# A change to a kernel

A Trainium2 kernel in Tile. Each change is traced through the code before it is run; then its result is given, and at the end why.

## The inputs

From the reference program:

~~~python
D_MODEL = 1024
BATCH = 1
SEQ = 2048
DEPTH = 2
DEC_BATCH = 1
DEC_SEQ = 32
PAST_LEN = 4096
CHUNK = 64
N_A_LAYERS = DEPTH // 2
N_B_LAYERS = DEPTH - N_A_LAYERS
A_HEADS = 8
A_DK = 128
A_DV = 128
A_QK = A_HEADS * A_DK
A_VW = A_HEADS * A_DV
CONV_W = 4
CONV_DIM = 2 * A_QK + A_VW
A_IN = CONV_DIM + A_VW + 2 * A_HEADS
B_Q_HEADS = 16
B_KV_HEADS = 4
B_GROUP = B_Q_HEADS // B_KV_HEADS
B_HD = 64
B_QW = B_Q_HEADS * B_HD
B_KVW = B_KV_HEADS * B_HD
B_IN = 2 * B_QW
WINDOW = 128
WINDOW_CHUNKS = WINDOW // CHUNK
ROPE_DIMS = B_HD // 4
ROPE_THETA = 500000.0
DN_ALPHA = (2 * DEPTH) ** 0.25
DN_BETA = (8 * DEPTH) ** -0.25
LN_EPS = 1e-5
RMS_EPS = 1e-6
kernel_name = 'yoco_gdn_swa_sink_stream_step'
_drawn_inputs = setup_inputs
def setup_inputs(seed: int = 0) -> dict:
    key = jax.random.key(seed)
    ks = jax.random.split(key, 24)
    def nrm(k, shape, scale):
        return jax.random.normal(k, shape, jnp.float32) * scale
    cache_rows = min(WINDOW, PAST_LEN)
    dt = jnp.exp(jax.random.uniform(ks[9], (N_A_LAYERS, A_HEADS), jnp.float32,
                                    minval=math.log(1e-3), maxval=math.log(1e-1)))
    return {
        'x_prompt': nrm(ks[0], (BATCH, SEQ, D_MODEL), 1.0),
        'x_sample': nrm(ks[1], (DEC_BATCH, DEC_SEQ, D_MODEL), 1.0),
        'state_delta': nrm(ks[2], (N_A_LAYERS, DEC_BATCH, A_HEADS, A_DK, A_DV), A_DK ** -0.5),
        'state_conv': nrm(ks[3], (N_A_LAYERS, DEC_BATCH, CONV_W - 1, CONV_DIM), 1.0),
        'cache_k': nrm(ks[4], (DEC_BATCH, cache_rows, B_KV_HEADS, B_HD), 1.0),
        'cache_v': nrm(ks[5], (DEC_BATCH, cache_rows, B_KV_HEADS, B_HD), 1.0),
        'a_w_in': nrm(ks[6], (N_A_LAYERS, D_MODEL, A_IN), D_MODEL ** -0.5),
        'a_conv_w': nrm(ks[7], (N_A_LAYERS, CONV_W, CONV_DIM), CONV_W ** -0.5),
        'a_log': jnp.log(jax.random.uniform(ks[8], (N_A_LAYERS, A_HEADS), jnp.float32, minval=1.0, maxval=16.0)),
        'a_dt_bias': dt + jnp.log(-jnp.expm1(-dt)),
        'a_norm_w': 1.0 + nrm(ks[10], (N_A_LAYERS, A_DV), 0.02),
        'a_w_out': nrm(ks[11], (N_A_LAYERS, A_VW, D_MODEL), (A_VW ** -0.5) * DN_BETA),
        'a_ln_g': 1.0 + nrm(ks[12], (N_A_LAYERS, D_MODEL), 0.02),
        'a_ln_b': nrm(ks[13], (N_A_LAYERS, D_MODEL), 0.02),
        'b_w_kv': nrm(ks[14], (D_MODEL, 2 * B_KVW), D_MODEL ** -0.5),
        'b_w_in': nrm(ks[15], (N_B_LAYERS, D_MODEL, B_IN), D_MODEL ** -0.5),
        'b_sinks': nrm(ks[16], (N_B_LAYERS, B_Q_HEADS), 0.5),
        'b_w_out': nrm(ks[17], (N_B_LAYERS, B_QW, D_MODEL), (B_QW ** -0.5) * DN_BETA),
        'b_ln_g': 1.0 + nrm(ks[18], (N_B_LAYERS, D_MODEL), 0.02),
        'b_ln_b': nrm(ks[19], (N_B_LAYERS, D_MODEL), 0.02),
    }
def setup_inputs(seed=0):
    import zlib
    import numpy as np
    out = dict(_drawn_inputs(seed))
    spreads = {}
    factors = {'a_norm_w': 8.0,
     'a_ln_g': 2.879,
     'a_ln_b': 2.677,
     'b_sinks': 64.0,
     'b_ln_g': 8.416,
     'b_ln_b': 8.252}
    for name, (base, spread) in spreads.items():
        noise = np.random.default_rng([zlib.crc32(name.encode()), seed]).standard_normal(out[name].shape)
        drawn = base * np.exp(spread * noise) if base else spread * noise
        out[name] = __import__('jax').numpy.asarray(drawn.astype(out[name].dtype))
    for name, factor in factors.items():
        out[name] = (out[name] * factor).astype(out[name].dtype)
    return out
~~~

## The kernel

This version passes the check below. Parts that the changes do not touch are left out, as marked.

~~~python
import itertools
import math
import types
from contextlib import ExitStack
import numpy as np
import concourse.bass as bass
import concourse.tile as tile
from concourse import mybir
F32 = mybir.dt.float32
F32R = mybir.dt.float32r
I32 = mybir.dt.int32
AF = mybir.ActivationFunctionType
# ... lines 13 to 17 left out
D = 1024
NP = 2048
NS = 32
NT = NP + NS
TB = 416
NB = NT // TB
KC = D // 128
# ... lines 25 to 29 left out
NTT = 17
def new_pool(tc, es, name, bufs=1, space=None, side=None):
    kw = {"reuse_waits": "tile"}
    if side is not None:
        kw["side"] = side
    if space is not None:
        kw["space"] = space
    return es.enter_context(tc.tile_pool(name=name, bufs=bufs, **kw))
# ... lines 38 to 72 left out
class P1:
    FREE = 15
    def __init__(self, tc, left, right, mid, I, O, T, G):
        self.tc, self.nc, self.I, self.O, self.T, self.G = tc, tc.nc, I, O, T, G
# ... lines 77 to 80 left out
        self.resr = new_pool(tc, right, "p1_resr", 1, side="right")
        self.big = new_pool(tc, mid, "p1_big", 2, side="right")
        self.one = one = new_pool(tc, mid, "p1_one", 1, side="right")
        self.ppr = new_pool(tc, right, "p1_psr", 4, PSUM, side="right")
        self.pt = new_pool(tc, mid, "p1_pt", 2, PSUM, side="right")
        self.turn = 0
# ... lines 87 to 118 left out
    def ps(self):
        self.turn += 1
        return (self.ppl if self.turn % 3 == 0 else self.ppr).tile([128, 512], F32, tag="ps", name="ps")
    def qkv(self):
        nc, I, T, G, big, one = self.nc, self.I, self.T, self.G, self.big, self.one
# ... lines 124 to 216 left out
    def ordered(self, R, parts):
        nc, I = self.nc, self.I
# ... lines 219 to 221 left out
        for i in range(self.FREE + 1, 24):
            c = self.conv(i - 1, R, parts)
            nxt = self.row(i)
            following = split_fetched(nc, self.wp, raw, nc.gpsimd)
# ... lines 226 to 239 left out
            R, w = nxt, following
# ... lines 241 to 531 left out
class Delta:
# ... lines 533 to 535 left out
    BUFS = 2
    SPLIT = 25, 23
    ORDER = """
# ... lines 539 to 542 left out
        at0+2 o1+0 y1+1 ks0+1 e0+1 U32+1 ks1+1 Lk+3 v2+1 v3+1 GA2+1 gth+0 sq1+0 Lv0+2 Lv1+2 WL+1 X+0
        Lz1+0 Lq0+3 ta1+1 v4+1 gz1+0 GA0+2 u1+1 e1+1 R+0 gz2+0
"""
    def __init__(self, tc, es, I, O, T, G):
        self.nc, self.I, self.O, self.T, self.G = tc.nc, I, O, T, G
        nc = tc.nc
        R = "right"
        self.one = one = new_pool(tc, es, "d_one", 1, side=R)
        self.two = new_pool(tc, es, "d_two", 2, side=R)
        self.four = new_pool(tc, es, "d_four", 4, side=R)
        self.sml = new_pool(tc, es, "d_sml", 1, side=R)
        self.keep = self.two
# ... lines 555 to 576 left out
    def load(self, ch, name, halves=(0, 1)):
# ... lines 578 to 588 left out
        elif name == "E":
            ch.E = self.two.tile([128, 8, 128], F32, tag="E", name="E")
# ... lines 591 to 617 left out
    def weighted(self, ch, q):
        n, hs = ch.n, self.heads(q)
        if "npr" not in ch.__dict__:
            ch.npr = self.two.tile([128, 8, 128], F32, tag="npr", name="npr")
# ... lines 622 to 631 left out
    def turned(self, ch):
        n = ch.n
        ch.L = self.two.tile([128, 32, 32], F32, tag="L", name="L")
# ... lines 635 to 723 left out
        at = self.four.tile([128, 4, 128], F32, tag="at", name="at")
# ... lines 725 to 742 left out
    def changed(self, ch, q):
        n, vp = ch.n, ch.__dict__.pop(f"vp{q}")
        vs = self.two.tile([128, 4, 128], F32, tag="vs", name="vs")
# ... lines 746 to 758 left out
    def output(self, ch, q):
        n, op = ch.n, ch.__dict__.pop(f"op{q}")
        if "o" not in ch.__dict__:
            ch.o = self.two.tile([128, 8, 128], F32, tag="o", name="o", bufs=1)
            ch.X = self.two.tile([128, 8], F32, tag="Xo", name="Xo")
# ... lines 764 to 784 left out
    def root(self, ch):
        ch.r = self.two.tile([128, 8], F32, tag="ro_y", name="ro_y")
# ... lines 787 to 803 left out
    def steps(self):
        D = Delta
# ... lines 806 to 815 left out
        for q in range(2):
            two = {"G": self.blocks, "N": self.weighted, "gq": self.pairs, "at": self.inside, "ks": self.recall,
# ... lines 818 to 820 left out
            for name, f in two.items():
# ... lines 822 to 843 left out
        return not (ch.pool is not None and (name in self.INVERT or name in self.HELD))
    def run(self, chunks, S, gate, second, side, done):
        order = [(t[:t.index("+")], int(t[t.index("+") + 1:])) for t in self.ORDER.split()]
        steps, last = self.steps(), len(chunks) - 1
# ... lines 848 to 900 left out
class Ahead(Delta):
    BUFS = 1
    def __init__(self, tc, es, left, I, O, T, G):
        self.nc, self.I, self.O, self.T, self.G = tc.nc, I, O, T, G
        self.keep = new_pool(tc, left, "a_keep", 2, side="left")
        self.one = new_pool(tc, es, "a_one", 1, side="right")
        self.two = self.sml = self.one
        self.four = new_pool(tc, es, "a_four", 2, side="right")
        self.pa = new_pool(tc, es, "a_pa", 2, PSUM, side="right")
# ... lines 910 to 915 left out
            self.load(own, "k")
            tmp.k = own.k
            tmps.append(tmp)
        yield
        for name in ("gb", "q"):
            self.load(chunks[0], name)
        for ch, tmp in zip(chunks, tmps):
            self.load(tmp, "E")
            yield
            yield
            yield
            for q in range(2):
                self.blocks(tmp, q)
                self.weighted(tmp, q)
                yield
            self.gather(tmp)
            self.unit(tmp)
            yield
            self.turned(tmp)
            yield
            for _ in self.chain(tmp, self.nc.vector, 0, 31, "tm"):
                yield
                yield
            ch.Tt, ch.ready = tmp.Tt, True
def split_out_weights(nc, room, src, kept):
    for k in range(kept.shape[1]):
        for c in (slice(0, D // 2), slice(D // 2, D)):
            pool, tag = room.parts
            t = pool.tile([128, 3, D // 2], F32R, tag=tag, name="wo_parts")
            raw = t[:, 0].bitcast(F32)
            nc.sync.dma_start(raw, src[k][:, c])
            nc.scalar.copy(t[:, 1], raw)
            nc.gpsimd.tensor_tensor(out=t[:, 2], in0=raw, in1=t[:, 1], op=ALU.subtract)
            nc.sync.dma_start(kept[:, k, :, c].rearrange("a p d -> p a d"), t[:, 1:3].bitcast(F32))
            yield
def load_whole_weights(nc, pool, kept):
    hi, lo = (pool.tile([128, KC, D], F32R, tag=n, name=n) for n in ("wo_hi", "wo_lo"))
    yield hi, lo
    for k in range(KC):
        nc.scalar.dma_start(hi[:, k, :].bitcast(F32), kept[0, k])
        yield
        nc.scalar.dma_start(lo[:, k, :].bitcast(F32), kept[1, k])
        yield
def ln_tables(queue, pool, g, b):
    gt = pool.tile([128, D], F32, tag="ln_g", name="ln_g")
    bt = pool.tile([128, D], F32, tag="ln_b", name="ln_b")
    queue.dma_start(gt[:], g.partition_broadcast(128))
    queue.dma_start(bt[:], b.partition_broadcast(128))
    return gt, bt
def low_part(ghi, glo, n):
    return ghi[:, :, n:2 * n] if n <= 64 else glo[:, :, :n]
def out_products(nc, ps, ghi, glo, w, k, n):
    a, z = k == 0, k == KC - 1
    hi, lo = w
    if n <= 64:
        nc.tensor.matmul(ps[:2 * n], ghi[:, k, :2 * n], hi, start=a, stop=z, skip_group_check=True)
        nc.tensor.matmul(ps[:n], ghi[:, k, :n], lo, start=False, stop=z, skip_group_check=True)
        return
    nc.tensor.matmul(ps[:n], ghi[:, k, :n], hi, start=a, stop=False)
    nc.tensor.matmul(ps[:n], ghi[:, k, :n], lo, start=False, stop=False)
    nc.tensor.matmul(ps[:n], glo[:, k, :n], hi, start=False, stop=z)
def add_products(nc, r, glo, ps, cs, n):
    V = nc.vector
    V.scalar_tensor_tensor(out=r[:n, cs], in0=r[:n, cs], scalar=ALPHA, in1=ps[:n], op0=ALU.mult, op1=ALU.add)
    if n <= 64:
        second = glo[:].bitcast(F32).rearrange("p k t -> p (k t)")[:n, cs]
        nc.scalar.copy(second, ps[n:2 * n])
        V.tensor_tensor(out=r[:n, cs], in0=r[:n, cs], in1=second, op=ALU.add)
class OutNorm:
    def __init__(self, tc, es, name, side, I, pre, banks, kept):
        self.nc = nc = tc.nc
        self.one = new_pool(tc, es, name + "_one", 1, side=side)
        self.two = new_pool(tc, es, name + "_two", 2, side=side)
        self.pp = new_pool(tc, es, name + "_pp", banks, PSUM, side=side)
        self.tabs, self.queue = None, nc.sync
        self.tables = lambda: ln_tables(nc.scalar, self.one, I[pre + "_ln_g"], I[pre + "_ln_b"])
        self.rest = load_whole_weights(nc, self.one, kept)
        self.w = next(self.rest)
    def fetch(self, src, n):
        g = self.one.tile([128, KC, 128], F32, tag="g", name="g")
# ... lines 996 to 1005 stand in the diff
        return self.pp.tile([128, 512], F32, tag="po", name="po")
    def cast(self, g, n):
        ghi = self.two.tile([128, KC, 128], F32R, tag="g_hi", name="g_hi")
        self.nc.scalar.copy(ghi[:, :, :n], g[:, :, :n])
        return ghi
    def low(self, g, ghi, n):
        glo = self.two.tile([128, KC, 128], F32R, tag="g_lo", name="g_lo")
        self.nc.vector.tensor_tensor(out=low_part(ghi, glo, n), in0=g[:, :, :n], in1=ghi[:, :, :n], op=ALU.subtract)
        return ghi, glo
    def tile(self, parts, r, n):
        nc, V = self.nc, self.nc.vector
        ghi, glo = parts
        st = self.two.tile([128, 2, 6], F32, tag="st", name="st")
        w = self.w
        for c in range(2):
            cs = slice(c * 512, c * 512 + 512)
            ps = self.bank(c)
            for k in range(KC):
                out_products(nc, ps, ghi, glo, (w[0][:, k, cs], w[1][:, k, cs]), k, n)
                if k % 2 == 1:
                    yield (4 if n <= 64 else 6) * 0.227
            add_products(nc, r, glo, ps, cs, n)
            V.bn_stats(out=st[:n, c, :], in_=r[:n, cs])
        self.stats = st
    def scaled(self, r, n, st):
        nc, V = self.nc, self.nc.vector
        mv = self.two.tile([128, 2], F32, tag="mv", name="mv")
        V.bn_aggr(out=mv[:n], in_=st[:n])
        ve = self.two.tile([128, 1], F32, tag="ve", name="ve")
        V.tensor_scalar(out=ve[:n], in0=mv[:n, 1:2], scalar1=LN_EPS, scalar2=None, op0=ALU.add)
        rs = self.two.tile([128, 1], F32, tag="ln_y", name="ln_y")
        drain(newton_column(nc, self.two, ve, rs, n, "ln"))
        nb = self.two.tile([128, 1], F32, tag="nb", name="nb")
        V.tensor_scalar(out=nb[:n], in0=mv[:n, 0:1], scalar1=rs[:n, 0:1], scalar2=-1.0, op0=ALU.mult, op1=ALU.mult)
        return lambda: nc.scalar.activation(r[:n], r[:n], AF.Identity, bias=nb[:n, 0:1], scale=rs[:n, 0:1])
    def affine(self, r, n, st):
        V, tabs = self.nc.vector, self.tabs
        V.tensor_tensor(out=r[:n], in0=r[:n], in1=tabs[0][:n], op=ALU.mult)
        V.tensor_tensor(out=r[:n], in0=r[:n], in1=tabs[1][:n], op=ALU.add)
class O1:
    def __init__(self, tc, es, I, O, T, G):
        self.nc, self.I, self.T, self.G = tc.nc, I, T, G
        self.on = OutNorm(tc, es, "o1", "left", I, "a", 2, T["wo"])
        self.steps, self.room = 0, None
    def fetch(self, c0, row, n):
        return self.on.fetch(self.T["g"][c0 // 128, :, :, :n], n)
    def rows(self, c0, row, n):
        return self.on.rows(self.I["x"][row:row + n, :], n)
    def affine(self, last, c0, row, n):
        self.on.affine(*last)
        self.nc.sync.dma_start(self.T["h"][row:row + n, :], last[0][:n])
    def turned(self, h, c0, row, n):
        hT = self.room().rearrange("p a b -> p (a b)")
        self.nc.vector.transpose(hT[:n], h[:n])
        rows = self.T["hT"].rearrange("h (c j) t -> j (h c) t", j=32)
        for a in range(0, n, 32):
            self.nc.sync.dma_start(rows[:, :, c0 + a:c0 + a + 32],
                                   hT[a:a + 32].rearrange("j (c i) -> j c i", i=32))
    def tiles(self, tiles, ready, more):
        on, last, parts, beside = self.on, None, [], ()
        for t in tiles[:2]:
            while not ready(t):
                yield 1.0
            g = self.fetch(*t)
            yield 0.0
# ... lines 1071 to 1077 stand in the diff
                yield from (out for out in beside if out)
            for j, out in enumerate(on.tile(parts.pop(0), r, t[2])):
                yield out
                next(beside, None)
                if j == 0 and last:
                    normalise = on.scaled(*last)
                elif j == 1:
                    if last:
                        normalise()
                    for c in coming:
                        parts.append(on.low(g, high, c[2]))
                    coming = tiles[i + 2:i + 3]
                    for c in coming:
                        while not ready(c):
                            yield 1.0
                        g = self.fetch(*c)
                elif j == 3 and last:
# ... lines 1095 to 1105 stand in the diff
        normalise()
        self.affine(last, *tiles[-1])
        yield from itertools.islice(end, 2)
        self.turned(last[0], *tiles[-1])
        yield from end
class P2:
    K, V, Q, Z = 0, 2, 4, 12
    FETCH, SUM, CAST, SUB, STEPS = 12, 5, 3, 2, 2
    EARLY, LATE = 4, 2
    HELD = 5
    PAIRS = (1, 2), (3, 4)
    RAWS, KEPT = 6, 3
    def __init__(self, tc, right, front, spare, I, O, T, G):
        self.tc, self.nc, self.I, self.O, self.T = tc, tc.nc, I, O, T
        self.ident = G["ident"]
        self.res0 = new_pool(tc, right, "p2_res0", 1, side="right")
        self.wk = new_pool(tc, right, "p2_wk", 11, side="right")
        self.ring = [new_pool(tc, right, "p2_wa", 1, side="right")]
        self.raws = [new_pool(tc, right, "p2_raw", 1, side="right")]
        self.ring.append(new_pool(tc, front, "p2_wb", 1, side="right"))
        self.raws.append(new_pool(tc, spare, "p2_raw2", 1, side="right"))
        self.wsums = new_pool(tc, spare, "p2_sums", 1, side="right")
        self.ppr = new_pool(tc, spare, "p2_psr", 2, PSUM, side="right")
        self.slots = self.EARLY + self.LATE
        self.sub = self.nc.gpsimd
        self.turned = [1, 2] * 3 + [0] + [3, 4] * 3
    def open_left(self, left):
        self.res = new_pool(self.tc, left, "p2_res", 1, side="left")
        self.tab = new_pool(self.tc, left, "p2_tab", 1, side="left")
        self.px = new_pool(self.tc, left, "p2_px", 2, PSUM, side="left")
        self.pz = new_pool(self.tc, left, "p2_pz", 2, PSUM, side="left")
        self.py = new_pool(self.tc, left, "p2_py", 2, PSUM, side="left")
        self.load_tables()
    def out(self):
        return self.wk.tile([128, TB], F32, tag="o", name="o")
    def raw_act(self, src):
        t = self.wk.tile([128, TB], F32, tag="o", name="act_raw")
        self.nc.sync.dma_start(t[:], src)
        return t
    def load0(self, a):
        if a == 0:
            self.x0 = tuple(self.res0.tile([128, KC, TB], F32R, tag=t, name=t) for t in ("act_hi", "act_lo"))
        h, l = self.x0
        raws = [(k, self.raw_act(self.T["hT"][k, :, 0:TB])) for k in (a, a + 1)]
        for _ in range(4):
            yield
        for k, t in raws:
            self.nc.scalar.copy(h[:, k, :], t[:])
            self.rest(self.nc.gpsimd, l[:, k, :], t[:], h[:, k, :])
    @staticmethod
    def rest(P, lo, raw, hi):
        P.tensor_tensor(out=lo, in0=raw, in1=hi, op=ALU.subtract)
    def fetch(self, unit):
        for n, i in enumerate(unit.tiles):
            q = unit.slots[n]
            t = self.raws[q // self.KEPT > 0].tile([128, KC, 128], F32, tag=f"raw{q}", name="w_raw")
            self.nc.sync.dma_start(t[:], self.I["b_w"][i])
            unit.raws.append(t)
    def cast(self, p, j):
        pool = self.ring[j // self.EARLY]
        p.w = tuple(pool.tile([128, 4, 128], F32R, tag=f"{t}{j}", name=t) for t in ("w_hi", "w_lo"))
        (self.nc.gpsimd.tensor_copy if self.late else self.nc.scalar.copy)(p.w[0][:], p.src())
    ACTS = ("b11", "b21", "t2", "t1", "t3", "t4", "b22")
    def first_loads(self):
        self.begin(0, [self.raw_act] * 5)
    def first_pair(self, spare):
        self.acts = new_pool(self.tc, spare, "p2_act", self.HELD, side="right")
        for _ in range(self.HELD):
            self.bring(self.take_act)
    def operands(self):
        self.x = {n: tuple(self.res.tile([128, 4, TB], F32R, tag=n + t, name=n + t) for t in "hl") for n in self.ACTS}
    def take_act(self, src):
        t = self.acts.tile([128, TB], F32, tag="a", name="act_raw")
        self.nc.sync.dma_start(t[:], src)
        return t
    def presum(self, pair, load, pace, slices=range(4), hold=0):
        c, d = self.PAIRS[pair]
        P, T = self.nc.gpsimd, self.T
        for k in slices:
            b11, b12, b22, b21 = [load(T["hT"][i, :, b * TB:(b + 1) * TB])
# ... lines 1186 to 1204 left out
    def begin(self, pair, loads):
        self.parts = [(pair, name, k) for name in self.ACTS for k in range(4)]
        self.coming = []
        for load in loads:
            self.bring(load)
    def bring(self, load):
        if self.parts:
            self.coming.append((self.load(*self.parts.pop(0), load), load))
# ... lines 1213 to 1217 left out
    def operand(self, pair, name):
        h, l = self.x[name]
        last = None
        for k in range(5):
            if k < 4:
                raw, load = self.coming.pop(0)
# ... lines 1224 to 1232 left out
    def product(unit, n, src, rhs, ps, start, stop, after=None, sum=None, act=None):
        return types.SimpleNamespace(unit=unit, n=n, src=src, rhs=rhs, ps=ps, start=start, stop=stop, after=after,
                                     sum=sum, act=act)
    def single(self, i, new_ps):
        u = types.SimpleNamespace(tiles=(i,), raws=[], ps=None)
# ... lines 1238 to 1249 left out
    def group(self, i, pair):
        c, d = self.PAIRS[pair]
        nc, V, f = self.nc, self.nc.vector, self.scale(i)
        u = types.SimpleNamespace(tiles=(i, i + 1), raws=[], o={}, s={})
# ... lines 1254 to 1286 left out
        def new(act, n, src, name, start, after=None, sum=None):
# ... lines 1288 to 1297 left out
        out, last = [], None
# ... lines 1299 to 1304 left out
    def plan(self, first, between, late, late_ps):
        def singles(tiles, ps):
            return [p for i in tiles for p in self.single(i, ps)]
        one, a = self.groups(0)
        two, b = self.groups(1)
        between = singles(between, self.ps)
        last = singles([self.Z + 1], self.ps)
        for n in a:
            self.then(a[n], self.operand(1, a[n].act[1]))
        early = [*singles(first, self.ps), *one, between[0], a["P4"], a["P3"], *between[1:], *two, last[0], b["P4"],
# ... lines 1315 to 1319 left out
        self.side = itertools.chain(*(self.operand(0, n) for n in self.ACTS), self.presum(1, self.take_act, 6),
                                    self.later_pair())
# ... lines 1322 to 1327 left out
        p.after = after
# ... lines 1329 to 1334 left out
    def fetches(self, products, kept):
# ... lines 1336 to 1340 left out
        for j, p in enumerate(products):
# ... lines 1342 to 1347 left out
            for m in range(len(u.tiles)):
# ... lines 1349 to 1385 left out
    now, later, side, beside = 0, (), iter(()), iter(())
# ... lines 1387 to 1396 left out
    def out_weights(self):
        nc, I, T, w = self.nc, self.I, self.T, D // 2
        for _ in range(8):
            yield
        for k in range(KC):
            for c in (slice(0, w), slice(w, D)):
# ... lines 1403 to 1422 left out
    def finish(self, c, i, b):
# ... lines 1424 to 1428 left out
        elif i < self.Q:
            self.delay(lambda: self.turn(c, i - self.V, b), 2)
# ... lines 1431 to 1471 left out
    def turn(self, c, half, b):
# ... lines 1473 to 1481 left out
class Attention:
    EARLY = 4
    LATE = 5
    def __init__(self, tc, left, I, O, T, G):
        self.tc, self.nc, self.I, self.O, self.T, self.G = tc, tc.nc, I, O, T, G
# ... lines 1487 to 1489 left out
        self.two = new_pool(tc, left, "t_two", 3, side=L)
# ... lines 1491 to 1500 left out
        self.held = {}
        self.pend = []
        self.data = {}
    def weights(self, pool, a, z):
        w = pool.tile([128, 2, z - a, D], F32R, tag="wo", name="wo")
# ... lines 1506 to 1513 left out
    def open_right(self, right):
        tc, I = self.tc, self.I
        R = "right"
        self.oone = new_pool(tc, right, "u_one", 1, side=R)
        self.otwo = new_pool(tc, right, "u_two", 2, side=R)
# ... lines 1519 to 1567 left out
    def finish(self, t0, n, graw):
        nc, V, pool = self.nc, self.nc.vector, self.otwo
        x = types.SimpleNamespace(t0=t0, n=n, graw=graw)
        x.r = pool.tile([128, D], F32, tag="r", name="r", bufs=4)
# ... lines 1572 to 1591 left out
    def stats(self, x, c):
# ... lines 1593 to 1630 left out
    def sampled_keys(self):
        nc, I, T, one, two = self.nc, self.I, self.T, self.one, self.two
# ... lines 1633 to 1639 left out
        qs = two.tile([128, 8, NS], F32, tag="qs", name="qs")
        zs = two.tile([128, 8, 128], F32, tag="zs", name="zs")
# ... lines 1642 to 1684 left out
    def start(self, n):
        qs = self.two.tile([128, 2, 8, 64], F32, tag="qs", name="qs")
# ... lines 1687 to 1690 left out
    def gate(self, n):
        zs = self.two.tile([128, 8, 128], F32, tag="zs", name="zs")
# ... lines 1693 to 1749 left out
    def run(self, gates, opened):
        order = list(range(8, 32)) + list(range(8))
        last = len(order)
# ... lines 1753 to 1777 left out
        def turn(i, p):
# ... lines 1779 to 1805 left out
        turn(0, 0)
        copies(0, 0)
        fill(2)
        turn(0, 1)
# ... lines 1810 to 1812 left out
        po = done = following = stored = None
        for i in range(last):
            c = (i + 1) % 2
            if i >= 3 and c == 0:
                done, po = po, following
# ... lines 1818 to 1835 left out
            turn(i + 1, 0)
# ... lines 1837 to 1845 left out
            if i >= 4:
                x = po if c else done
                if x:
                    self.stats(x, 1 - c)
# ... lines 1850 to 1856 left out
            if c == 1 and i >= 2:
                following = self.finish(*self.pend.pop(0)) if i > 2 else opened()
                self.cast(following)
                self.rest(following)
# ... lines 1861 to 1870 left out
            turn(i + 1, 1)
# ... lines 1872 to 1880 left out
        self.stats(po, 0)
        some = self.finish(*sampled)
# ... lines 1883 to 1887 left out
        self.stats(po, 1)
# ... lines 1889 to 1895 left out
        for c in range(2):
# ... lines 1897 to 1899 left out
            self.stats(some, c)
        self.store(po)
        for c in range(2):
# ... lines 1903 to 1910 left out
            self.stats(end, c)
# ... lines 1912 to 1918 left out
            try:
                self.owed -= next(self.gen)
            except StopIteration:
                self.done = True
    def rest(self):
        self.give(1e9)
def program(tc, I, O, T, G):
    nc = tc.nc
    left, right, mid = ExitStack(), ExitStack(), ExitStack()
    p1 = P1(tc, left, right, mid, I, O, T, G)
    p1.qkv()
    z = p1.z((0, 1, 2), p1.ps, nc.gpsimd, p1.w24)
    with tc.manual_schedule(engines={ET.PE, ET.DVE}):
        for a, b in ((2, 5), (2, 4), (1, 4)):
            for _ in range(a):
                next(p1.tail)
            for _ in range(b):
                next(z)
        drain(p1.tail)
    nc.sync.dma_start(O["conv"][:, :, :], p1.convo[:])
    mid.close()
    zp = new_pool(tc, left, "p1_z", 2, side="left")
    p1.room = zp, ("zth", "z")
    chunks = [Chunk(NP, NS)] + [Chunk(t * 128, 128) for t in range(16)]
    chunks[0].pool = zp
    ahead = Ahead(tc, mid, left, I, O, T, G).inverses(chunks[:2])
    next(ahead)
    p1.parts = new_pool(tc, mid, "p1_wo", 2, side="right"), "wo_parts"
    with tc.manual_schedule(engines={ET.PE, ET.DVE}):
        for _ in range(24):
            next(z)
        for i, _ in enumerate(ahead):
            if i < 8 or i % 2:
                next(z, None)
            if i % 12 == 8:
                next(p1.wo, None)
        drain(z)
        drain(p1.wo)
    w = p1.first_gate(nc.gpsimd)
    raw = p1.late_raw(zp, 1)
    mid.close()
    right.close()
    delta = Delta(tc, right, I, O, T, G)
    S = delta.sampled(zp)
    sent = set()
    o1 = []
    def side(o):
        if o is None:
            left.close()
            o1.append(O1(tc, left, I, O, T, G))
            o1[0].room = lambda: delta.four.tile([128, KC, 128], F32, tag="k", name="hT", bufs=Delta.BUFS)[:]
        else:
            next(o1[0].on.rest, None)
            if o1[0].steps == 16:
                o1[0].on.tabs = o1[0].on.tables()
            o1[0].steps += 1
    def outputs():
        tiles = [(t * 128, t * 128, min(128, NT - t * 128)) for t in (*range(14), NTT - 1, 14, 15)]
        yield from o1[0].tiles(tiles, lambda t: t[0] in sent, more)
    def more(i):
        if 3 <= i < 6:
            for _ in range(4):
                next(p2[0].main)
                yield
        elif 6 <= i < 10:
            yield from p2[0].load0(2 * i - 12)
        elif 11 <= i < 15:
            yield from p2[0].presum(0, p2[0].raw_act, 2, (i - 11,), 3)
        elif i == 16:
            p2[0].first_loads()
            yield from p2[0].go(4)
        elif i == 17:
            yield from p2[0].go(4)
    p2 = []
    second = Filler(outputs())
    def done(ch):
        sent.add(ch.t0)
    with tc.manual_schedule(engines={ET.PE, ET.DVE, ET.Activation, ET.SP}):
        delta.run(chunks, S, LateGate(p1, zp, w, raw), second, side, done)
    right.close()
# ... lines 1999 to 2005 stand in the diff
    p2[0].plan((5, 6, 7, 9, 10, 11, 1), (0, 2, 3, 14, 15), (4, 8, 12, *range(16, 20)), lambda: later[0].next_bank())
    with tc.manual_schedule(engines={ET.PE, ET.DVE, ET.Activation, ET.SP}):
        second.rest()
    last.close()
    p2 = p2[0]
    with tc.manual_schedule(engines={ET.PE, ET.DVE, ET.Activation, ET.Pool, ET.SP}):
        p2.first_pair(spare)
        left.close()
        p2.open_left(left)
        p2.sub = nc.vector
        p2.operands()
        p2.build()
        p2.beside = p2.out_weights()
        drain(p2.go(p2.left))
        p2.finish_all()
        p2.late = True
    left.close()
    spare.close()
    att = Attention(tc, left, I, O, T, G)
    later.append(att)
    def gates():
        for m in range(14):
            next(p2.main)
            next(p2.main)
            if m == 4:
                att.load_keys(12, 32)
                att.load_values(12, 32)
                early = att.early_weights()
            elif m == 6:
                next(early)
            elif m == 8:
                drain(early)
            elif m == 10:
                front.close()
                drain(att.middle_weights(left))
            yield
        drain(p2.main)
        p2.finish_all()
        yield
    def opened():
        right.close()
        att.open_right(right)
        late_weights = att.load_late()
        next(late_weights)
        first = att.finish(*att.pend.pop(0))
        drain(late_weights)
        att.load_keys(0, 6)
        att.load_values(0, 6)
        return first
    with tc.manual_schedule(engines={ET.PE, ET.DVE, ET.Activation, ET.Pool, ET.SP}):
        att.load_keys(6, 12)
        att.start(8)
        att.load_values(6, 12)
        att.start(10)
        att.gate(8)
        att.gate(10)
        att.run(gates(), opened)
    left.close()
    right.close()
def make_consts(tc, I, pool):
    nc = tc.nc
    G = {}
    G["ident"] = pool.tile([128, 128], F32, tag="ident", name="ident")
    raw = pool.tile([128, 12], F32, tag="sinks", name="sinks")
    G["sinks"] = pool.tile([128, 12, 2], F32, tag="twice", name="twice")
    def load_sinks():
        for i in range(2):
            nc.sync.dma_start(raw[i * 64:i * 64 + 64, 0:8], I["sinks"][i].partition_broadcast(64))
        for i in range(4):
            nc.sync.dma_start(raw[i * 32:i * 32 + 32, 8:12], I["sinks_s"][i].partition_broadcast(32))
        nc.vector.tensor_copy(G["sinks"][:], raw[:].unsqueeze(2).to_broadcast([128, 12, 2]))
    G["load_sinks"] = load_sinks
    for name in ("hn", "eq", "ekd", "egl", "ngc"):
        G[name] = pool.tile([128, NTT, H], F32, tag=name, name="t_" + name)
    return G
OUT_SHAPES = {
    "conv": (128, 24, 6),
    "p_delta": (8, 128, 128),
    "s_delta": (8, 128, 128),
    "k_last": (2, 128, 160),
# ... lines 2086 to 2088 left out
    "y": (NT, D),
# ... lines 2090 to 2092 left out
def host_inputs(inp):
# ... lines 2094 to 2112 left out
    out["a_w_out"] = c(inp["a_w_out"][0].reshape(KC, 128, D))
# ... lines 2114 to 2122 left out
    wo = inp["b_w_out"][0].reshape(2, 2, 4, 64, D)
    out["b_w_out"] = c(wo.transpose(1, 2, 0, 3, 4).reshape(KC, 128, D))
# ... lines 2125 to 2142 left out
SCRATCH = {
# ... lines 2144 to 2148 left out
    "wo": (2, KC, 128, D),
    "wob": (2, KC, 128, D),
# ... lines 2151 to 2155 left out
    "h": (NT, D),
# ... lines 2157 to 2169 left out
    arrays, I, O = {}, {}, {}
    for k, a in host.items():
        arrays[f"in_{k}"] = a
        I[k] = nc.dram_tensor(f"in_{k}", a.shape, F32, kind="ExternalInput").ap()
# ... lines 2174 to 2205 left out
~~~

## The check

Each version is built for the chip and then run in the instruction-level simulator with its race detector on. The run must end, and the outputs must be finite and agree with the reference within bounds. A version can fail by a data race, a semaphore race, a deadlock, NaN or inf, wrong values, a read of memory that it has not written, or a refusal by the build. The simulator fills memory that was never written with NaN and refuses most reads of bytes that still belong to an earlier tile. Tile gives a tile its slot at its first write; tiles of one tag take their slots in the order in which the code first writes them, while other ready work may be reordered; a deadlock over slots is found when the kernel is built.

## Change 1, to the kernel above

~~~diff
--- before.py
+++ after.py
@@ -996,10 +996,13 @@
         self.queue.dma_start(g[:, :, :n], src)
         return g
     def rows(self, src, n):
-        r = self.two.tile([128, D], F32, tag="r", name="r")
+        pool = self.third if self.third and self.turn % 3 == 0 else self.two
+        self.turn += bool(self.third)
+        r = pool.tile([128, D], F32, tag="r", name="r")
         self.queue.dma_start(r[:n], src)
         return r
-    spare = None
+    spare = third = None
+    turn = 0
     def bank(self, c):
         if c and self.spare:
             return self.spare()
@@ -1071,7 +1074,7 @@
             parts.append(on.low(g, on.cast(g, t[2]), t[2]))
         r = self.rows(*tiles[0])
         yield 0.0
-        high, coming = None, ()
+        high, coming, following = None, (), None
         for i, t in enumerate(tiles):
             beside = itertools.chain(beside, more(i))
             if i + 1 == len(tiles):
@@ -1095,11 +1098,11 @@
                     self.affine(last, *tiles[i - 1])
                 elif j == 4 and last:
                     self.turned(last[0], *tiles[i - 1])
-                if j == 6 and i + 1 < len(tiles):
+                if j >= (2 if on.third else 6) and not following and i + 1 < len(tiles):
                     following = self.rows(*tiles[i + 1])
             for c in coming:
                 high = on.cast(g, c[2])
-            last, r = (r, t[2], on.stats), following
+            last, r, following = (r, t[2], on.stats), following, None
         end = more(len(tiles))
         normalise = on.scaled(*last)
         yield from itertools.islice(end, 2)
@@ -1999,7 +2002,7 @@
     front, spare = ExitStack(), ExitStack()
     p2.append(P2(tc, right, front, spare, I, O, T, G))
     last = ExitStack()
-    hp = new_pool(tc, last, "o1_hT", 2, side="right")
+    o1[0].on.third = hp = new_pool(tc, last, "o1_hT", 1, side="right")
     o1[0].room = lambda: hp.tile([128, KC, 128], F32, tag="hT", name="hT")[:]
     o1[0].on.spare = p2[0].ps
     later = []
~~~

### Trace

1. Hunks in diff order.
- `OutNorm.rows`: tag `r` ([128, 1024] F32, 4096 bytes per partition) comes from `self.third` when that is set and `turn % 3 == 0`, otherwise from `self.two` (2 buffers). `turn` advances only while `third` is set.
- Class attributes `third = None` and `turn = 0` are new beside `spare`.
- `O1.tiles`: `following` starts as None.
- The row load for tile i+1 moves from `j == 6` to `j >= 2` once `on.third` is set, guarded by `not following`. It stays at 6 otherwise.
- `following` is cleared at the end of each tile.
- `program`: pool `o1_hT` drops from 2 buffers to 1 and is stored as `o1[0].on.third`. Tag `hT` keeps one slot there and tag `r` gains one.

2. Space. Does the pool grow? Before: `hT` is [128, 8, 128] F32 = 4096 bytes, times 2 = 8192. After: `hT` 4096 x 1 plus `r` 4096 x 1 = 8192. The side and the stack position (`last`, right) are the same, so the footprint is equal to the byte.

3. Names. `o1[0].on.third` is set on the `OutNorm` object. `rows` reads `self.third` on that object, and `O1.tiles` reads `on.third` with `on = self.on`. They are the same object. The class body runs `spare = third = None` and `turn = 0`, so reads before the assignment find None and 0. No printed `OutNorm` method is called `turn` or `third`. Inside `rows` the local `pool.tile` is the pool's method, not `OutNorm.tile`. The tests `if self.third` and `not following` use a pool and a tile as truth values. Ordinary objects are true, and a tile of 128 rows would be true by length too. Nothing printed gives either another truth value.

4. How many times does `j` run? `on.tile` yields at k = 1, 3, 5, 7 for c = 0 and c = 1, that is 8 yields, j = 0..7. So both j = 2 and j = 6 are reached for every tile, n = 32 included. The load is made once per tile because `following` is non-None afterwards. It is cleared by `last, r, following = (r, t[2], on.stats), following, None`, whose right side is evaluated first, so r receives the loaded tile. On the last tile `i + 1 < len(tiles)` is false and r becomes None. After the loop only `last` is used, so no None reaches an instruction.

5. Row slots in the steady state. Question: does the load at j = 2 of tile i ask for a slot that is still held by work written later? That would be a deadlock, since SP and DVE are kept in code order by `manual_schedule`. At j = 2, r(i) is in use. r(i-1) is still needed by `self.affine(last, ...)` at j = 3 (two DVE operations and the h store) and by `self.turned(last[0], ...)` at j = 4. Three live rows need three slots. With turns 0, 1, 2, 3, 4, 5 the slots go T, two, two, T, two, two. Any three consecutive rows hold T and both slots of `two`. r(i+1) reuses the slot of r(i-2), whose last accesses were the h store at j = 3 of tile i-1 and the transpose at j = 4 of tile i-1. Both stand earlier in the code than the new DMA. No backward wait arises.

6. The switch. `third` is None during `delta.run`, so the generator is paused somewhere when it is set. `more(3)` uses `p2[0]`, and `p2` is empty until after that run, so the pause lies no later than the early part of tile 3. Each pause is tried.
- Before r(0) was loaded: r0 = T, r1 and r2 in `two`, r3 = T at j = 2 of tile 2. r0 was turned at j = 4 of tile 1. Free.
- Paused in tile 2 at a j below 6: r1 = A is perhaps not yet turned, r2 = B, and r3 goes to T, never used. At tile 3, j = 2, r4 takes A, done at j = 4 of tile 2. At tile 4, r5 takes B, done in tile 3. At tile 5, r6 takes T, done in tile 4.
- Paused in tile 2 after j = 6: r3 is already in A (r1 turned at j = 4), and `not following` stops a second load. Tile 3 loads r4 into T. Tile 4 loads r5 into B (r2 turned in tile 3). Tile 5 loads r6 into A (r3 turned in tile 4).
No phase of the pause asks too early.

7. A middle and the last trip. Taking the first phase of step 6, tile 8: r9 has turn 9, slot T, last held by r6, turned in tile 7. For i = 15, the last load is r16, turn 16, 16 % 3 = 1, slot in `two` from r13, the older of the two held there, turned in tile 14. After the loop `normalise`, `affine` and `turned` use only r16.

8. `hT` with one buffer. `turned` lets DVE transpose into `hT`, then SP stores it in n/32 = 4 DMAs (1 for n = 32). The next transpose, one tile later, must wait for those stores. A DMA has landed only when its full semaphore count arrives, as the Trainium skill states under "Two DMAs through the same engine are not ordered". Tile inserts that wait from the slot release. Can it close a cycle? The stores are on SP before any SP work of the following tile. Printed SP instructions ahead of them (`rows`, `fetch`, `raw_act`, the h store) wait on slots or data whose users come earlier in the code. The transpose in tile i thus waits only on earlier instructions. The cost is time. The gap is about eight product groups.

9. Does the earlier row load change SP order harmfully? At j = 1 `fetch(g)` is issued, at j = 2 now the row, at j = 3 the h store, at j = 4 the `hT` stores. The row reads `self.I["x"]`, an input nobody writes. The h and `hT` stores keep their order against `load0` and `presum`, so DRAM reads of `T["hT"]` see the same writes before them. In tile i, `rows` precedes the affine of r(i-1) but touches other bytes.

10. Is the new row fully written before use? The DMA fills `r[:n]`. `add_products`, `bn_stats`, the activation, `affine` and `transpose` all use `[:n]`. For the 32-row tile the remaining partitions are not read. All operands start at partition 0, so the DVE instructions with two SBUF inputs stay in one quadrant.

11. Opening and closing. T sits on bytes formerly of the second `hT` slot. Its first DMA follows `right.close()` in code, and the pool has `reuse_waits`, so it waits on the Delta tiles there. `last.close()` stands after `second.rest()`, when every user of r has been written. `p2_act` then takes the space (5 x 1664 = 8320 bytes), its SP loads standing behind the h and `hT` stores and waiting on their releases.

12. Weighing. No arithmetic operand, PSUM bank or matmul flag changes. The riskiest new access is the row DMA at j = 2, while the previous row is still awaiting its affine and its transpose. It is closed by `pool = self.third if self.third and self.turn % 3 == 0 else self.two`, which gives three consecutive rows three slots. What remains is a builder surprise over the single `hT` slot or over truth values. The forecast is a pass.

Verdict before the run: it passes the check (chance of passing: 87 in 100).

### Result

The version passed the check. It also gave the right result on a Trainium2 chip.

## Why change 1 passed

A near version deadlocked:

~~~text
DeadlockException: Deadlock detected!
Tile r_11923 (needed by I-11924, InstDMACopy from kernel.py::1001) is waiting for a slot of tag 'r' (without tag= or offset=, a tile's tag is its name) of pool 'o1_two' (bufs=2); all of that tag's slots are held by r_11635, r_11826.
If the tiles on a line above must be live at the same time, raise bufs= for their tag or give some of them another tag.
  line 2178, in kernel: with tile.TileContext(nc, schedule_with_timeline_sim=True) as tc, ExitStack() as es:
~~~

From that version to this one:

~~~diff
--- before.py
+++ after.py
@@ -997,6 +997,7 @@
         return g
     def rows(self, src, n):
-        self.turn += 1
-        r = (self.third if self.third and self.turn % 3 == 0 else self.two).tile([128, D], F32, tag="r", name="r")
+        pool = self.third if self.third and self.turn % 3 == 0 else self.two
+        self.turn += bool(self.third)
+        r = pool.tile([128, D], F32, tag="r", name="r")
         self.queue.dma_start(r[:n], src)
         return r
~~~

At `j >= 2` of tile i the load of row i+1 is asked for while row i is in use and row i-1 still awaits `self.affine` at j = 3 and `self.turned` at j = 4. Three rows are live, against two slots in `o1_two` and one in `hp`.

The weak place is the switch. Rows loaded before `third` is set all lie in `o1_two`, so the first early load may find both its slots held and must go to `hp`. `self.turn += bool(self.third)` keeps the count at 0 until then, and `self.turn % 3 == 0` is tested before the increment, so the first load after the switch always takes `hp`. Any three consecutive rows after it use three slots, and the slot each load reuses was released by code already written.

The near version ran `self.turn += 1` on every call, before the test. Its count at the switch depended on the rows already loaded. The message shows the outcome: `r_11923` waits for tag `r` of `o1_two`, `all of that tag's slots are held by r_11635, r_11826`. Which row numbers these are is not printed; the fourth or fifth row (counts 4 and 5) is likely. The slot limit comes from the message; the phase rule comes from the code.

The trace in hindsight. The forecast was right, and step 6 decided it: the first load after the switch goes to the third slot, and later loads follow in order.

Step 6 says "Each pause is tried", but its bullets cover only before r(0) and two points of tile 2. Pauses in tiles 0 and 1 are missing; a pause in tile 0 before j = 6 gives r1 = T, r2 and r3 in `two`, with r0 turned in tile 1. A pause later in tile 0, or in tile 1 before j = 6, gives r2 = T and puts r3 in the slot of r0, again turned in tile 1. A pause in tile 1 after j = 6 goes on as the second bullet does. A pause at the first yield of tile 3, also missing, goes on as the third does. So its conclusion holds.

Step 10 says "All operands start at partition 0", but `ps[n:2 * n]` starts at partition 32 for n = 32. That is a ScalarE copy with one input, so the closing point about DVE stands.

Step 11's placement of pools rested on unseen builder behaviour. The pass settles the doubts of step 12 about the single `hT` slot and truth values in this build.

To carry over. When a load is moved earlier and an extra slot is added midway through a rotation, check that the first load after the switch takes the extra slot whatever number of tiles was loaded before it.
